# A change to a kernel

A Trainium2 kernel in raw Bass. Each change is traced through the code before it is run; then its result is given, and at the end why.

## The inputs

From the reference program:

~~~python
D_MODEL = 1024
BATCH = 1
SEQ = 512
DEPTH = 2
CHUNK = 64
N_MIXERS = 2
FOX_HEADS = 8
FOX_HEAD_DIM = D_MODEL // FOX_HEADS
Q_BLOCK = 128
RET_HEADS = 4
RET_QK_DIM = D_MODEL // RET_HEADS
RET_V_DIM = 2 * D_MODEL // RET_HEADS
D_FF = -(-8 * D_MODEL // (3 * 256)) * 256
ROPE_BASE = 10000.0
EPS = 1e-6
N_FOX_LAYERS = (DEPTH + 1) // 2
N_RET_LAYERS = DEPTH // 2
N_NSA_LAYERS = (DEPTH + N_MIXERS - 1) // N_MIXERS
N_DIFF_LAYERS = DEPTH // N_MIXERS
REL_BUCKETS = 32
REL_MAX_DIST = 128
N_BIAS_MAPS = 16
NSA_HEADS = 16
NSA_GROUPS = 4
NSA_HPG = NSA_HEADS // NSA_GROUPS
NSA_HEAD_DIM = D_MODEL // NSA_HEADS
NSA_WIDTH = NSA_HEADS * NSA_HEAD_DIM
NSA_KV = NSA_GROUPS * NSA_HEAD_DIM
CMP_BLOCK = 32
CMP_STRIDE = 16
CMP_HIDDEN = 2 * NSA_HEAD_DIM
SEL_BLOCK = 64
SEL_TOPK = 8
WINDOW = 512
NSA_QBLOCK = 64
NSA_SPLIT_SIZES = [NSA_WIDTH] + [NSA_KV] * 6 + [3 * NSA_HEADS, NSA_WIDTH]
NSA_IN = sum(NSA_SPLIT_SIZES)
DIFF_HEADS = 8
DIFF_HALF = D_MODEL // (2 * DIFF_HEADS)
def setup_inputs(seed=0):
    out = dict(first_inputs(seed))
    for name, value in second_inputs(seed + 1).items():
        if name != "x":
            out[name + "_2"] = value
    return out
def setup_inputs(seed=0):
    import zlib
    import numpy as np
    out = dict(_drawn_inputs(seed))
    spreads = {}
    factors = {}
    for name, (base, spread) in spreads.items():
        noise = np.random.default_rng([zlib.crc32(name.encode()), seed]).standard_normal(out[name].shape)
        drawn = base * np.exp(spread * noise) if base else spread * noise
        out[name] = __import__('jax').numpy.asarray(drawn.astype(out[name].dtype))
    for name, factor in factors.items():
        out[name] = (out[name] * factor).astype(out[name].dtype)
    return out
~~~

## The kernel

This version passes the check below. Parts that the changes do not touch are left out, as marked.

~~~python
import math
from contextlib import ExitStack
import numpy as np
import concourse.bass as bass
from concourse import mybir
F32 = mybir.dt.float32
F32R = mybir.dt.float32r
ACT = mybir.ActivationFunctionType
ALU = mybir.AluOpType
AX = mybir.AxisListType
S = 512
D = 1024
FF = 2816
EPS = 1e-6
NEG = -1e30
BIG = 3e38
LAMBDA_INIT = 0.8 - 0.6 * math.exp(-0.3)
BUCKET_STARTS = (16, 19, 21, 24, 27, 31, 35, 40, 46, 52, 59, 67, 77, 87, 99, 113)
def bucket(lag):
    if lag < 16:
        return lag
    return 15 + sum(lag >= b for b in BUCKET_STARTS)
# ... lines 23 to 40 left out
    seen = (p[:, None] // 64) <= (t[None, :] // 64)
# ... lines 42 to 50 left out
    def __init__(self, sem, step=1):
        self.sem, self.step, self.value = sem, step, 0
    def up(self):
        self.value += self.step
        return (self.sem, self.value)
class Queue:
    def __init__(self, engine, sem):
        self.engine = engine
        self.done = Counter(sem)
        self.waited = {}
        self.last = None
    def wait(self, *tokens):
        for t in tokens:
            if t is None:
                continue
            if isinstance(t, list):
                self.wait(*t)
                continue
            sem, value = t
            if self.waited.get(id(sem), 0) >= value:
                continue
            self.waited[id(sem)] = value
            self.engine.wait_ge(sem, value)
    def do(self, fn, *tokens):
        self.wait(*tokens)
        tok = self.done.up()
        fn(self.engine).then_inc(tok[0], 1)
        self.last = tok
        return tok
    def quiet(self, fn, *tokens):
        self.wait(*tokens)
        fn(self.engine)
    def dma(self, fn, counter, *tokens):
        self.wait(*tokens)
        tok = counter.up()
        fn(self.engine).then_inc(tok[0], 16)
        return tok
class Ring:
    def __init__(self, bufs):
        self.bufs = bufs
        self.free = [[] for _ in bufs]
        self.n = 0
    def take(self):
        i = self.n % len(self.bufs)
        self.n += 1
        return i, self.bufs[i], self.free[i]
def build(nc, I, C, out, scratch):
    ctx = ExitStack()
    with ctx:
        names = [0]
        def sem(name):
            return ctx.enter_context(nc.semaphore(name))
        def alloc(stack, name, shape, dt=F32):
            names[0] += 1
            return stack.enter_context(nc.sbuf_tensor(f"{name}_{names[0]}", shape, dt))
        pe, act, dve = Queue(nc.tensor, sem("s_pe")), Queue(nc.scalar, sem("s_act")), Queue(nc.vector, sem("s_dve"))
        pool, sp = Queue(nc.gpsimd, sem("s_pool")), Queue(nc.sync, sem("s_sp"))
        def everyone():
            return [q.last for q in (pe, act, dve, pool) if q.last]
        bank = [ctx.enter_context(nc.psum_tensor(f"bank{i}", [128, 512], F32)) for i in range(8)]
        bank_free = [[] for _ in range(8)]
        X = alloc(ctx, "x", [128, 4, D])
# ... lines 113 to 123 left out
        def load(dst, src, *tokens):
            c = misc_sems[misc_n[0] % len(misc_sems)]
            misc_n[0] += 1
            return pool.dma(lambda e: e.dma_start(dst, src), c, (c.sem, c.value) if c.value else None, *tokens)
        raw_sem = [Counter(sem(f"s_raw{i}"), 16) for i in range(4)]
        raw_ring, hl_ring = Ring(raws), Ring(hls)
        specs = []
        def tiles(w, r0, nk, c0, nc_):
            return w[r0:r0 + nk * 128, c0:c0 + nc_].rearrange("(t p) n -> p t n", p=128)
        def plan(name, r0, nk, cols):
            specs.append((name, r0, nk, cols))
        W = {
# ... lines 136 to 139 left out
        def block8(name, cols):
            nk = 1024 // sum(n for _, n in cols)
            for r0 in range(0, D, nk * 128):
                plan(name, r0, nk, cols)
        FFG = [(0, 256)] + [(256 + g * 512, 512) for g in range(5)]
        def plan_ffn(i):
            def gu(g):
                c0, n = FFG[g]
                block8(f"ffi{i}", [(c0, n)])
                block8(f"ffi{i}", [(FF + c0, n)])
            def o(g):
                c0, n = FFG[g]
                for half in range(2):
                    for r0 in range(c0, c0 + n, 256):
                        plan(f"ffo{i}", r0, 2, [(half * 512, 512)])
# ... lines 155 to 198 left out
            view = buf[:, 0:nk * width].rearrange("p (t n) -> p t n", t=nk)
            at = 0
            for c0, k in cols:
                tok = sp.dma(lambda e, a=at, c0=c0, k=k: e.dma_start(view[:, :, a:a + k], tiles(W[name], r0, nk, c0, k)),
                             raw_sem[i], free)
                at += k
            raw_done[n] = (i, buf, nk, width, tok)
        def split_next():
            n = cursor["hl"]
            if n >= len(specs):
                return
            cursor["hl"] += 1
            i, buf, nk, width, tok = raw_done.pop(n)
            j, (wh, wl), free = hl_ring.take()
            m = nk * width
            t1 = act.do(lambda e: e.activation(wh[:, 0:m], buf[:, 0:m], ACT.Copy), tok, free)
            t2 = dve.do(lambda e: e.tensor_tensor(wl[:, 0:m], buf[:, 0:m], wh[:, 0:m].bitcast(F32), ALU.subtract), t1, tok, free)
            raw_ring.free[i] = [t1, t2]
            load_raw()
            hl_done[n] = (j, wh[:, 0:m].rearrange("p (t n) -> p t n", t=nk),
                          wl[:, 0:m].rearrange("p (t n) -> p t n", t=nk), nk, [t1, t2])
        def mm(dst, lhsT, rhs, start, stop):
            return lambda e: e.matmul(dst, lhsT, rhs, start=start, stop=stop)
        def product(mode, n_rows, banks, operand, ready, width, evacuate):
            n_out = width // 128 if mode == "F" else 4
            if mode == "F" and width % 128:
                n_out = 1
            k0 = 0
            turn_late()
            while k0 < n_rows:
                j, wh, wl, nk, wtok = hl_done.pop(cursor["use"])
                cursor["use"] += 1
                first, last = k0 == 0, k0 + nk == n_rows
                for o in range(n_out):
                    if first:
                        pe.wait(bank_free[banks[o]])
                    pe.wait(wtok)
                    for k in range(nk):
                        pe.wait(ready[k0 + k] if mode == "F" else ready[k0 + k][o])
                        h, l = operand(k0 + k)
                        if mode == "F":
                            f1 = min(width, o * 128 + 128)
                            a, b = wh[:, k, o * 128:f1], wl[:, k, o * 128:f1]
                            dst = bank[banks[o]][0:f1 - o * 128, :]
                            parts = [(a, h), (a, l), (b, h)]
                        else:
                            dst = bank[banks[o]][:, 0:width]
                            hs, ls = h[:, o * 128:o * 128 + 128], l[:, o * 128:o * 128 + 128]
                            parts = [(hs, wh[:, k, :]), (hs, wl[:, k, :]), (ls, wh[:, k, :])]
                        for q, (x, y) in enumerate(parts):
                            start = first and k == 0 and q == 0
                            stop = last and k == nk - 1 and q == 2
                            fn = mm(dst, x, y, start, stop)
                            if stop or (k == nk - 1 and q == 2 and o == n_out - 1):
                                t = pe.do(fn)
                                if o == n_out - 1:
                                    hl_ring.free[j] = [t]
                            else:
                                pe.quiet(fn)
                    if last:
                        bank_free[banks[o]] = evacuate(o, bank[banks[o]], t)
                k0 += nk
                split_next()
        late = []
        def turn_late(last=3):
            while late and late[0][0] <= last:
                late.pop(0)[1]()
        held = []
        def release():
            if held:
                j, t = held.pop(0)
                hl_ring.free[j] = [t]
                split_next()
        def product_by_tile(outs, operand, ready):
            chunks = [hl_done.pop(cursor["use"] + n) for n in range(4)]
            cursor["use"] += 4
            for o in range(4):
                c, stops = 0, []
                cols = slice(o * 128, o * 128 + 128)
                for n_chunks, banks, _ in outs:
                    pe.wait(bank_free[banks[o]])
                    dst, k0 = bank[banks[o]][:, :], 0
                    for cc in range(n_chunks):
                        j, wh, wl, nk, wtok = chunks[c]
                        if c == 3:
                            turn_late(o + 1)
                        pe.wait(wtok)
                        for k in range(nk):
                            pe.wait(ready[k0 + k][o])
                            h, l = operand(k0 + k)
                            parts = [(h[:, cols], wh[:, k, :]), (h[:, cols], wl[:, k, :]), (l[:, cols], wh[:, k, :])]
                            for q, (x, y) in enumerate(parts):
                                end = k == nk - 1 and q == 2
                                fn = mm(dst, x, y, cc == 0 and k == 0 and q == 0, cc == n_chunks - 1 and end)
                                if end:
                                    t = pe.do(fn)
                                else:
                                    pe.quiet(fn)
                        if o == 3:
                            held.append((j, t))
                        k0 += nk
                        c += 1
                    stops.append(t)
                if o == 3:
                    release()
                    release()
                for (_, banks, evacuate), t in zip(outs, stops):
                    bank_free[banks[o]] = evacuate(o, bank[banks[o]], t)
            while held:
                release()
        flip = [0]
        def swap_banks():
            flip[0] ^= 1
        def banks4():
            flip[0] ^= 1
            return [0, 1, 2, 3] if flip[0] else [4, 5, 6, 7]
        def ht(k):
            return HTh[:, k, :], HTl[:, k, :]
        def project(mode, width, evacuate, operand=ht, ready=ht_ready):
            product(mode, 8, banks4(), operand, ready, width, evacuate)
        def project_by_half(evacuate):
            banks, chunks = banks4(), [hl_done.pop(cursor["use"] + n) for n in range(2)]
            cursor["use"] += 2
            for o in range(2):
                pe.wait(bank_free[banks[o]])
            for half in range(2):
                cols = slice(half * 256, half * 256 + 256)
                for c, (j, wh, wl, nk, wtok) in enumerate(chunks):
                    pe.wait(wtok)
                    for o in range(2):
                        f = slice(o * 128, o * 128 + 128)
                        for k in range(nk):
                            kk = c * nk + k
                            pe.wait(ht_ready[kk][2 * half], ht_ready[kk][2 * half + 1])
                            h, l = ht(kk)
                            dst = bank[banks[o]][:, cols]
                            for q, (x, y) in enumerate([(wh, h), (wh, l), (wl, h)]):
                                start = half == 0 and kk == 0 and q == 0
                                end = k == nk - 1 and q == 2
                                fn = lambda e: e.matmul(dst, x[:, k, f], y[:, cols], start=start,
                                                        stop=half == 1 and c == 1 and end, skip_group_check=True)
                                if end:
                                    t = pe.do(fn)
                                else:
                                    pe.quiet(fn)
                        if half == 1 and c == 1:
                            bank_free[banks[o]] = evacuate(o, bank[banks[o]], t)
                    if half == 1:
                        held.append((j, t))
                        if c == 0:
                            release()
                turn_late()
            release()
        def project_by_tile(evacuate, operand=ht, ready=ht_ready):
            product_by_tile([(4, banks4(), evacuate)], operand, ready)
        def rstd(cells, ss, scale, *tokens):
            v, r, a, out_ = cells
            t = dve.do(lambda e: e.tensor_scalar(v, ss, scale, EPS, ALU.mult, ALU.add), *tokens)
            t = act.do(lambda e: e.activation(a, v, ACT.Sqrt), t)
            t = dve.do(lambda e: e.reciprocal(r, a), t)
            t = dve.do(lambda e: e.tensor_tensor(a, r, r, ALU.mult), t)
            t = dve.do(lambda e: e.scalar_tensor_tensor(out=a, in0=a, scalar=-0.5, in1=v, op0=ALU.mult, op1=ALU.mult), t)
            t = dve.do(lambda e: e.scalar_tensor_tensor(out=out_, in0=a, scalar=1.5, in1=r, op0=ALU.add, op1=ALU.mult), t)
            return out_, t
        class Rows:
            def __init__(self, stack, gain_row, fetch=load):
                self.gain = alloc(stack, "gain", [128, D])
                self.junk = alloc(stack, "junk", [128, 512])
                self.cells = alloc(stack, "cells", [128, 4, 8])
                self.phase = everyone()
                t = fetch(self.gain[:, :], gain_row.partition_broadcast(128), self.phase)
                if fetch is load:
                    self.t_gain = pool.do(lambda e: e.tensor_scalar(self.gain[:, :], self.gain[:, :], -0.5, None, ALU.mult), t)
                else:
                    self.t_gain = act.do(lambda e: e.activation(self.gain[:, :], self.gain[:, :], ACT.Copy, scale=-0.5), t)
                self.sums = [[] for _ in range(4)]
                self.t_junk = list(self.phase)
            def squares(self, t, src, *tokens):
                if src.shape[-1] == D:
                    self.squares(t, src[:, 0:512], *tokens)
                    return self.squares(t, src[:, 512:D], *tokens)
                c = len(self.sums[t])
                tok = act.do(lambda e: e.activation(self.junk[:, :], src, ACT.Square, scale=1 / 32, accum_out=self.cells[:, t, c:c + 1]),
                             self.t_junk, *tokens)
                self.t_junk = [tok]
                self.sums[t].append(tok)
                return tok
            def root(self, t):
                v, a, r, n, o = (self.cells[:, t, c:c + 1] for c in range(2, 7))
                m0, m1 = self.cells[:, t, 0:1], self.cells[:, t, 1:2]
                t = dve.do(lambda e: e.scalar_tensor_tensor(out=v, in0=m0, scalar=EPS, in1=m1, op0=ALU.add, op1=ALU.add),
                           self.sums[t])
                t = act.do(lambda e: e.activation(a, v, ACT.Sqrt), t)
                t = dve.do(lambda e: e.reciprocal(r, a), t)
                t = dve.do(lambda e: e.scalar_tensor_tensor(out=n, in0=r, scalar=r, in1=v, op0=ALU.mult, op1=ALU.mult), t)
                t = dve.do(lambda e: e.scalar_tensor_tensor(out=o, in0=n, scalar=3.0, in1=r, op0=ALU.subtract, op1=ALU.mult), t)
                return o, t
        class IntoHT(Rows):
            def __init__(self, stack, gain_row, fetch=load):
                super().__init__(stack, gain_row, fetch)
                self.t_xn = {}
            def scale(self, t):
                r, tr = self.root(t)
                b = xn[t % 2]
                self.t_xn[t] = dve.do(lambda e: e.scalar_tensor_tensor(
                    out=b[:, :], in0=X[:, t, :], scalar=r, in1=self.gain[:, :],
                    op0=ALU.mult, op1=ALU.mult), tr, self.t_gain, x_ready[t], xn_free[t % 2])
# ... lines 406 to 424 left out
            def turn(t):
                norm.turn(t, [t, t + 4], stop[t])
# ... lines 427 to 458 left out
        def add_and_square(norm):
            def first(half, t, ps, tok):
                free = add_to_x(half)(t, ps, tok)
                norm.squares(t, X[:, t, half * 512:half * 512 + 512], free)
                return free
            return first
        def add_to_x(half):
            def evac(t, ps, tok):
                xs = X[:, t, half * 512:half * 512 + 512]
                d = dve.do(lambda e: e.tensor_tensor(xs, xs, ps[:, :], ALU.add), tok, x_ready[t])
                x_ready[t] = [d]
                return [d]
            return evac
        def pair(ps_ap, h_ap, l_ap, *tokens):
            t1 = act.do(lambda e: e.activation(h_ap, ps_ap, ACT.Copy), *tokens)
            t2 = dve.do(lambda e: e.tensor_tensor(l_ap, ps_ap, h_ap.bitcast(F32), ALU.subtract), t1, *tokens)
            return [t1, t2]
        def lag_bias(buf, row, first, n):
            return bass.AP(tensor=buf[:, :].tensor, offset=first, ap=[[row, 128], [-1, n]])
        def softmax_rows(items, trows, seconds, s_banks, t_banks, phase):
# ... lines 479 to 508 left out
            def stage_weigh(n):
                state[n] = (state[n], items[n]["weigh"](state[n]))
            def stage_join(n):
                parts, tok = state[n]
                if "join" in items[n]:
                    tok = items[n]["join"](parts, tok)
                for m, (ti, si, *_) in enumerate(parts):
                    small_free[si] = [tok]
                    if m == 1:
                        rows[1].free[ti] = [tok]
                state[n] = (parts, tok)
# ... lines 520 to 539 left out
            N = len(items)
# ... lines 541 to 553 left out
        SM = 12
        smalls = alloc(ctx, "smalls", [128, SM, 4])
        def ffn(i, make_closing, extra=None):
            with ExitStack() as stack:
# ... lines 558 to 569 left out
                    def evac_gate(f, ps, tok):
                        t = act.do(lambda e: e.activation(sg[:, f, :], ps[:, :], ACT.Silu), tok, sg_free[f])
                        sig[f] = t
                        return [t]
                    def evac_up(f, ps, tok):
                        t = dve.do(lambda e: e.tensor_tensor(pr[:, f, :], ps[:, :], sg[:, f, :], ALU.mult),
                                   tok, sig[f], pr_free[f])
                        sg_free[f] = [t]
                        h = act.do(lambda e: e.activation(ah[g % 2][:, f, :], pr[:, f, :], ACT.Copy), t, a_free[g % 2])
                        l = dve.do(lambda e: e.tensor_tensor(al[g % 2][:, f, :], pr[:, f, :],
                                                             ah[g % 2][:, f, :].bitcast(F32), ALU.subtract), h)
                        pr_free[f] = [l]
                        a_ready.setdefault(g, []).append([[h, l]] * 4)
                        return [t]
                    project_by_half(evac_gate) if g == 0 else project("F", n, evac_gate)
                    project("F", n, evac_up)
                def down(g, evac):
                    operand = lambda k: (ah[g % 2][:, k, :], al[g % 2][:, k, :])
                    if g == 5:
                        product_by_tile([(2, banks4(), evac(0)), (2, banks4(), evac(1))], operand, a_ready[g])
                        return
                    for half in range(2):
                        product("T", FFG[g][1] // 128, banks4(), operand, a_ready[g], 512, evac(half))
                    a_free[g % 2] = [pe.last]
                close = make_closing(stack)
                gate(0)
# ... lines 596 to 602 left out
        def down_from_ht(evac, operand=ht, ready=ht_ready):
            project("T", 512, evac(0), operand, ready)
            project_by_tile(evac(1), operand, ready)
        def to_norm(stack, gain_row, weights_first=False):
            norm = IntoHT(stack, gain_row)
            return closing(norm, add_and_square(norm), None, weights_first)
        t_scr = [None]
        def bias_rows(stack):
# ... lines 611 to 613 left out
            phase = everyone()
            ones_t = pool.do(lambda e: e.memset(tab[32:33, :], 1.0), phase)
            t_tab = load(tab[0:32, :], I["rel_bias_table_2"], phase)
            t_oh = load(oh[:, :], C["c_bucket"], phase)
            def products():
                rv_t = []
                for half in range(2):
                    hs = slice(half * 512, half * 512 + 512)
                    b = banks4()[3]
                    pe.wait(bank_free[b], ones_t, t_tab, t_oh)
                    t = pe.do(lambda e: e.matmul(bank[b][0:16, :], tab[:, :], oh[:, hs], start=True, stop=True))
                    d = dve.do(lambda e: e.tensor_copy(rv[:, hs], bank[b][0:16, :]), t, phase)
                    bank_free[b] = [d]
                    rv_t.append(d)
                t_scr[0] = load(scratch, rv[:, :], rv_t)
# ... lines 629 to 632 left out
        def load_x(t):
            c = Counter(sem(f"s_x{t}"), 16)
            x_ready[t] = [sp.dma(lambda e: e.dma_start(X[:, t, :], x_rows[:, t, :]), c)]
# ... lines 636 to 655 left out
        with ExitStack() as stack:
            qT = alloc(stack, "qT", [128, 8, S])
            kT = alloc(stack, "kT", [128, 8, S])
            V = alloc(stack, "V", [128, 4, D])
# ... lines 660 to 672 left out
            def evac_f(f, ps, tok):
                z, u, lg, c = lf[:, 0, :], lf[:, 1, :], lf[:, 2, :], lf[:, 3, :]
                d = dve.do(lambda e: e.tensor_scalar(z, ps[0:8, :], bf[:, 0:1], None, ALU.add), tok, t_bf, phase)
                a = act.do(lambda e: e.activation(u, z, ACT.Abs), d)
                a = act.do(lambda e: e.activation(u, u, ACT.Exp, scale=-1.0), a)
                a = act.do(lambda e: e.activation(u, u, ACT.Ln, bias=1.0), a)
                g = dve.do(lambda e: e.scalar_tensor_tensor(out=lg, in0=z, scalar=0.0, in1=u, op0=ALU.min,
                                                            op1=ALU.subtract), a)
                o = dve.do(lambda e: e.memset(z, 1.0), g)
                t_f.append(dve.do(lambda e: e.tensor_tensor_scan(c, z, lg, 0.0, ALU.mult, ALU.add), o))
                return [d]
# ... lines 684 to 699 left out
            def evac_q(base):
                def evac(f, ps, tok):
                    t = act.do(lambda e: e.activation(qT[:, base + f, :], ps[:, :], ACT.Copy, scale=128 ** -0.5), tok, phase)
                    q_ready[base + f] = t
                    return [t]
                return evac
            def evac_k(base):
                def evac(f, ps, tok):
                    t = dve.do(lambda e: e.tensor_copy(kT[:, base + f, :], ps[:, :]), tok, phase)
                    k_ready[base + f] = t
                    return [t]
                return evac
            def evac_v(half):
                def evac(t, ps, tok):
                    d = dve.do(lambda e: e.tensor_copy(V[:, t, half * 512:half * 512 + 512], ps[:, :]), tok, phase)
                    v_ready.append(d)
                    return [d]
                return evac
            def head_prepare(h):
                j = h % 2
                a = [dve.do(lambda e: e.tensor_copy(Rc[j][r:r + 8, :], ident[r:r + 8, r + h:r + h + 1].to_broadcast([8, S])),
                            t_lr, t_id, lr_free[j]) for r in (0, 32)]
                c = [pool.do(lambda e: e.tensor_scalar(Lc[j][r:r + 8, :], ident[r:r + 8, r + h:r + h + 1].to_broadcast([8, S]),
                                                       -1.0, None, ALU.mult), t_lr, t_id, lr_free[j]) for r in (64, 96)]
                lr_tok[h] = a + c + t_lr
# ... lines 725 to 736 left out
            project("T", 512, evac_v(1))
            ht_done = [pe.last]
            p_free = [list(phase) for _ in range(3)]
            o_banks = [6, 7]
            def weigh_plain(parts):
                ti, si, buf, sm, te, width = parts[0]
                r = smalls[:, si, 2:3]
                t = dve.do(lambda e: e.reciprocal(r, sm), te)
                return dve.do(lambda e: e.tensor_scalar(buf, buf, r, None, ALU.mult), t, te)
            def fox_item(h, i):
                L = 128 * (i + 1)
                def scores(ps, free):
                    if i == 1 and h < 7:
                        head_prepare(h + 1)
                    pe.wait(free, q_ready[h], k_ready[h], lr_tok[h])
                    qs = slice(i * 128, i * 128 + 128)
                    pe.quiet(lambda e: e.matmul(ps[:, 0:L], qT[:, h, qs], kT[:, h, 0:L], start=True, stop=False))
                    t = pe.do(lambda e: e.matmul(ps[:, 0:L], Lc[h % 2][:, qs], Rc[h % 2][:, 0:L], start=False, stop=True))
                    if i == 3:
                        lr_free[h % 2] = [t]
                    return t
                s = (4 * h + i) % 3
                def dst():
                    return pT[s][:, 0:i + 1, :], p_free[s]
# ... lines 761 to 781 left out
        with ExitStack() as stack:
            V = alloc(stack, "Vr", [128, 4, 2048])
# ... lines 784 to 791 left out
            DT = alloc(sub, "DT", [128, 4, S])
# ... lines 793 to 800 left out
            def evac_rope(w, base):
                dst = qk[w]
                hold = {}
                def evac(f, ps, tok):
# ... lines 805 to 813 left out
                    a1 = dve.do(lambda e: e.tensor_tensor(dst[:, n, :], ps[:, :], cos, ALU.mult), tok, t_cs, phase)
                    g0 = pool.do(lambda e: e.tensor_tensor(dst[:, n - 1, :], dst[:, n - 1, :], tb[:, 1, :], ALU.subtract), a0, s1)
                    g1 = pool.do(lambda e: e.tensor_tensor(dst[:, n, :], dst[:, n, :], tb[:, 0, :], ALU.add), a1, s0)
                    tmp_ring.free[ti] = [g0, g1]
                    qk_ready[w][n - 1], qk_ready[w][n] = g0, g1
# ... lines 819 to 821 left out
            def evac_rv(h):
                def evac(t, ps, tok):
                    d = act.do(lambda e: e.activation(V[:, t, h * 512:h * 512 + 512], ps[:, :], ACT.Copy), tok, phase)
                    v_ready[h].append(d)
                    return [d]
                return evac
# ... lines 828 to 836 left out
            def ret_scores(h):
                toks = []
                pT = pTs[h % 2]
                for j in range(4):
# ... lines 841 to 846 left out
                    d = dve.do(lambda e: e.tensor_tensor(
                        pT[j][:, j * 128:], bank[j][:, 0:n], DT[:, h, 0:n], ALU.mult), pe.last, t_dt, p_free[h % 2])
                    bank_free[j] = [d]
                    toks.append(d)
                return toks
            def normalise(h, i, tok):
# ... lines 853 to 860 left out
                d = act.do(lambda e: e.activation(V[:, i, h * 512:h * 512 + 512], bank[4 + i][:, :], ACT.Identity,
                                                  bias=nm, scale=r), tn, tr, tok, pe.last)
                bank_free[4 + i] = [d]
                y_ready[(h, i)] = d
            ahead = ret_scores(0)
            for h in range(4):
# ... lines 867 to 869 left out
                for i in (3, 2, 1, 0):
                    bi = 4 + i
                    pe.wait(bank_free[bi], v_ready[h])
                    for j in range(i + 1):
# ... lines 874 to 877 left out
                        (pe.do if j == i else pe.quiet)(f)
                    normalise(h, i, pe.last)
                p_free[h % 2] = [pe.last]
            sub.close()
            flip[0] = 0
            for k in range(2):
                xn_free[k] = everyone()
            def evac_g(h):
                def evac(t, ps, tok):
                    ti, tb, free = tmp_ring.take()
                    a = act.do(lambda e: e.activation(tb[:, 0, :], ps[:, :], ACT.Silu), tok, free)
                    ys = V[:, t, h * 512:h * 512 + 512]
                    d = dve.do(lambda e: e.tensor_tensor(ys, ys, tb[:, 0, :], ALU.mult), a, y_ready[(h, t)])
                    tmp_ring.free[ti] = [d]
                    y_ready[(h, t)] = d
                    return [a]
                return evac
            for h in range(4):
                project("T", 512, evac_g(h))
            half_free = [[pe.last], [pe.last]]
            def turn(g):
                base = (g % 2) * 4
# ... lines 900 to 913 left out
            def out_group(g):
                base = (g % 2) * 4
                operand, ready = lambda k: ht(base + k), ht_ready[base:base + 4]
                if g == 3:
                    product_by_tile([(2, banks4(), close(0)), (2, banks4(), close(1))], operand, ready)
                    return
                for half in range(2):
                    product("T", 4, banks4(), operand, ready, 512, add_to_x(half))
                half_free[g % 2] = [pe.last]
            turn(0)
            for g in range(4):
# ... lines 925 to 927 left out
        def last_norm(stack):
            fin, norm = Rows(stack, I["final_norm"]), IntoHT(stack, I["norm_pre_2"][0])
            def between(t):
                r, tr = fin.root(t)
                x_ready[t] = [dve.do(lambda e: e.scalar_tensor_tensor(
                    out=X[:, t, :], in0=X[:, t, :], scalar=r, in1=fin.gain[:, :], op0=ALU.mult, op1=ALU.mult),
                    tr, fin.t_gain, x_ready[t])]
                norm.squares(t, X[:, t, :], x_ready[t])
            return closing(norm, add_and_square(fin), between)
        ffn(1, last_norm)
        def post_norm(gain_row, pre_row, operand=ht, ready=ht_ready):
            with ExitStack() as stack:
                post = Rows(stack, gain_row)
                Y = alloc(stack, "Y", [128, 4, D])
                norm = IntoHT(stack, pre_row) if pre_row is not None else None
                def first(half, t, ps, tok):
                    q = post.squares(t, ps[:, :], tok)
                    d = dve.do(lambda e: e.tensor_tensor(Y[:, t, half * 512:half * 512 + 512], ps[:, :],
                                                         post.gain[:, half * 512:half * 512 + 512], ALU.mult),
                               q, tok, post.t_gain, post.phase)
                    y_tok[t].append(d)
                    return [q, d]
                def between(t):
                    r, tr = post.root(t)
                    x_ready[t] = [dve.do(lambda e: e.scalar_tensor_tensor(
                        out=X[:, t, :], in0=Y[:, t, :], scalar=r, in1=X[:, t, :], op0=ALU.mult, op1=ALU.add),
                        tr, y_tok[t], x_ready[t])]
                    if norm:
                        norm.squares(t, X[:, t, :], x_ready[t])
                y_tok = [[] for _ in range(4)]
                if norm:
                    down_from_ht(closing(norm, first, between), operand, ready)
                    return
                def last(half):
                    def ev(t, ps, tok):
                        free = first(half, t, ps, tok)
                        if half:
                            between(t)
                            store(t)
                        return free
                    return ev
                down_from_ht(last, operand, ready)
        hold = ExitStack()
        Q0 = alloc(hold, "qn", [128, 8, S], F32R)
        def query(h):
            return Q0[:, h, :] if h < 8 else (HTh if h < 12 else HTl)[:, h % 4, :]
        def attended(t):
            return (HTh[:, 4 + t, :], HTl[:, 4 + t, :]) if t < 4 else (Q0[:, 2 * t - 8, :], Q0[:, 2 * t - 7, :])
        o_ready = [None] * 8
        with ExitStack() as stack:
            ks = alloc(stack, "ks", [128, 4, S], F32R)
            kw = alloc(stack, "kw", [128, 4, S], F32R)
            kl = [alloc(stack, "kl", [128, 2, S], F32R) for _ in range(2)]
            V = alloc(stack, "vn", [128, 4, S])
            Z = alloc(stack, "zn", [128, 8, S])
            kcmp = alloc(stack, "kcmp", [128, 4, 32], F32R)
            kcml = alloc(stack, "kcml", [128, 4, 32], F32R)
            vcmp = alloc(stack, "vcmp", [31, 4, 64])
            gate = alloc(stack, "gate", [128, 4, 48])
            anyc = alloc(stack, "anyc", [128, 4])
            BTs = [alloc(stack, "bt", [128, 896]) for _ in range(2)]
            phase = everyone()
            t_any = load(anyc[:, :], C["c_any"], phase)
            bt_free = [list(phase), list(phase)]
            bt_tok = {}
            def load_bt(h):
                src = bass.AP(tensor=scratch.tensor, offset=scratch.offset + h * 1024, ap=[[1, 128], [1, 896]])
                bt_tok[h] = load(BTs[h % 2][:, :], src, bt_free[h % 2], t_scr[0])
            load_bt(0)
            sub = ExitStack()
            kvc = [alloc(sub, "kvc", [128, 5, S]) for _ in range(2)]
            w2 = alloc(sub, "w2", [128, 2, 128])
            pev = alloc(sub, "pev", [128, 2])
            per = Z[0:32, 5, 0:128].rearrange("p (w n) -> p w n", w=2)
            gtf = Z[0:48, 7, :]
            hid = Z[:, 6, 0:248].rearrange("p (w n) -> p w n", w=2)
            t_gtf = []
            def evac_gate(f, ps, tok):
                t_gtf.append(act.do(lambda e: e.activation(gtf, ps[0:48, :], ACT.Sigmoid), tok, phase))
                return list(t_gtf)
            q_ready = [None] * 8
            part_free = [[], []]
            def evac_nq(base):
                def evac(f, ps, tok):
                    tile, b = base + f, f % 2
                    r = 64 * (tile // 2 % 2)
                    hi, lo = (x[:, b * S:b * S + S] for x in xn)
                    a = act.do(lambda e: e.activation(hi.bitcast(F32R), ps[:, :], ACT.Copy, scale=0.125), tok, part_free[b])
                    d = dve.do(lambda e: e.scalar_tensor_tensor(out=lo, in0=ps[:, :], scalar=0.125, in1=hi, op0=ALU.mult,
                                                                op1=ALU.subtract), a, tok, part_free[b])
                    toks = []
                    for par in range(2):
                        dst = query(2 * tile + par)
                        src = slice(64 * par, 64 * par + 64)
                        toks.append(act.do(lambda e: e.activation(dst[r:r + 64, :], hi[src, :], ACT.Copy), a, tok, phase))
                        toks.append(dve.do(lambda e: e.tensor_copy(dst[64 - r:128 - r, :], lo[src, :]), d, tok, phase))
                    part_free[b] = toks
                    q_ready[tile] = toks
                    return [a, d]
                return evac
            t_kvc = [[], []]
            t_pad = []
            for w in range(2):
                t_pad.append(dve.do(lambda e: e.memset(kvc[w][64:128, 0:4, 511:512], 0.0), phase))
                t_pad.append(dve.do(lambda e: e.memset(kvc[w][:, 4, :], 0.0), phase))
            def evac_c(f, ps, tok):
                w = f // 2
                toks = []
                for g2 in range(2):
                    g = 2 * (f % 2) + g2
                    src = ps[64 * g2:64 * g2 + 64, :]
                    toks.append(act.do(lambda e, src=src, g=g: e.activation(kvc[w][0:64, g, :], src, ACT.Copy), tok, phase))
                for g2 in range(2):
                    g = 2 * (f % 2) + g2
                    src = ps[64 * g2:64 * g2 + 64, 1:512]
                    toks.append(dve.do(lambda e, src=src, g=g: e.tensor_copy(kvc[w][64:128, g, 0:511], src), tok, phase, toks[:2]))
                t_kvc[w] += toks
                return toks
            k_ready = {}
            def evac_sw(f, ps, tok):
                w = f // 2
                dst, toks = (ks, kw)[w], []
                for g2 in range(2):
                    g, own, other = 2 * (f % 2) + g2, slice(64 * g2, 64 * g2 + 64), slice(64 - 64 * g2, 128 - 64 * g2)
                    a = act.do(lambda e: e.activation(dst[own, g, :], ps[own, :], ACT.Copy), tok, phase)
                    d = dve.do(lambda e: e.tensor_tensor(kl[w][own, f % 2, :], ps[own, :], dst[own, g, :].bitcast(F32),
                                                         ALU.subtract), a, tok, phase)
                    c = dve.do(lambda e: e.tensor_copy(dst[other, g, :], dst[own, g, :].bitcast(F32)), a, phase)
                    toks += [a, d, c]
                    k_ready[(w, g)] = [a, d, c]
                return toks
            v_ready = []
            def evac_nv(t, ps, tok):
                d = dve.do(lambda e: e.tensor_copy(V[:, t, :], ps[:, :]), tok, phase)
                v_ready.append(d)
                return [d]
            z_ready = [None] * 8
            def evac_z(base, dst, extra):
                def evac(f, ps, tok):
                    t = act.do(lambda e: e.activation(dst[:, base + f, :], ps[:, :], ACT.Silu), tok, extra)
                    z_ready[base + f] = t
                    return [t]
                return evac
            t_row = [load(per[:, 0, :], I["nsa_cmp_pe_k_2"][0], phase), load(per[:, 1, :], I["nsa_cmp_pe_v_2"][0], phase)]
            t_w1, t_w2 = [], []
            for w, n in enumerate("kv"):
                t_w2.append([load(w2[:, w, c * 64:c * 64 + 64], I[f"nsa_cmp_w2_{n}_2"][0], phase) for c in range(2)])
            def load_w1(n, *tokens):
                src = I[f"nsa_cmp_w1_{n}_2"][0].rearrange("(t p) n -> p t n", p=128)
                t_w1.append([load(xn[c][:, :].rearrange("p (t n) -> p t n", t=8), src[:, 8 * c:8 * c + 8, :], *tokens)
                             for c in range(2)])
            t_pe = []
            def position_rows():
                b = banks4()[0]
                pe.wait(bank_free[b], t_row)
                for w in range(2):
                    t = pe.do(lambda e: e.transpose(bank[b][0:64, w * 32:w * 32 + 32], per[:, w, :], ident[0:32, 0:32]))
                for w in range(2):
                    src = bank[b][0:64, w * 32:w * 32 + 32]
                    t_pe.append(dve.do(lambda e: e.tensor_copy(kvc[w][0:64, 4, 0:32], src), t, t_pad))
                    t_pe.append(dve.do(lambda e: e.tensor_copy(kvc[w][64:128, 4, 0:31], src[:, 1:32]), t, t_pad))
                bank_free[b] = list(t_pe)
            def hidden(w):
                b = banks4()[0]
                pe.wait(bank_free[b], t_w1[w], t_pe, t_kvc[w], t_pad)
                for t in range(16):
                    fn = (lambda e: e.matmul(bank[b][:, 0:155].rearrange("p (g c) -> p g c", g=5), xn[t // 8][:, t % 8 * 128:t % 8 * 128 + 128],
                                             kvc[w][:, :, 2 * t:2 * t + 481:16], start=t == 0, stop=t == 15))
                    tt = pe.do(fn) if t == 15 else pe.quiet(fn)
                c1 = dve.do(lambda e: e.tensor_copy(pev[:, w:w + 1], bank[b][:, 124:125]), tt, phase)
                a = act.do(lambda e: e.activation(hid[:, w, :], bank[b][:, 0:124], ACT.Silu, bias=pev[:, w:w + 1]), c1, tt, phase)
                bank_free[b] = [a]
                return a
            project_by_tile(evac_nv)
            load_w1("k", xn_free[0], xn_free[1])
            project("F", 512, evac_c)
            position_rows()
            project("F", 512, evac_sw)
            hid_t = [hidden(0)]
            load_w1("v", pe.last)
            project("F", 48, evac_gate)
            project("F", 512, evac_z(0, Z, phase))
            hid_t.append(hidden(1))
            b = banks4()[0]
            pe.wait(bank_free[b], t_gtf)
            for t in range(4):
                fn = lambda e, t=t: e.transpose(bank[b][:, t * 48:t * 48 + 48], gtf[:, t * 128:t * 128 + 128], ident[0:48, 0:48])
                tt = pe.do(fn) if t == 3 else pe.quiet(fn)
            t_gate = dve.do(lambda e: e.tensor_copy(gate[:, :, :], bank[b][:, 0:192].rearrange("p (t n) -> p t n", t=4)), tt, phase)
            bank_free[b] = [t_gate]
# ... lines 1118 to 1132 left out
            project("F", 512, evac_z(4, Z, phase))
            part_free = [xn_free[0] + xn_free[1] + [pe.last] + t_gtf + hid_t] * 2
            project("F", 512, evac_nq(0))
            project("F", 512, evac_nq(4))
            ht_done = [pe.last]
            sub_last = everyone()
            for k in range(2):
# ... lines 1140 to 1151 left out
            def cmp_scores(h):
# ... lines 1153 to 1167 left out
                d = dve.do(lambda e: e.tensor_reduce(y[:, :, 0], x[:, :, :], AX.X, ALU.max), d, sc_free[h % 2])
                d = pool.do(lambda e: e.tensor_tensor(x[:, :, :], x[:, :, :], y[:, :, 0:1].to_broadcast([128, 4, 31]), ALU.subtract), d)
                a = act.do(lambda e: e.activation(x[:, :, :], x[:, :, :], ACT.Exp), d)
                cmp_state[h] = a
            def cmp_weigh(h):
                x, y = sc[h % 2], scs[h % 2]
                a = cmp_state[h]
                d = dve.do(lambda e: e.tensor_reduce(y[:, :, 1], x[:, :, :], AX.X, ALU.add), a)
                d = dve.do(lambda e: e.reciprocal(y[:, :, 2], y[:, :, 1]), d)
                d = pool.do(lambda e: e.tensor_tensor(y[:, :, 2], y[:, :, 2], gate[:, :, 3 * h], ALU.mult), d, t_gate)
                d = pool.do(lambda e: e.tensor_tensor(x[:, :, :], x[:, :, :], y[:, :, 2:3].to_broadcast([128, 4, 31]), ALU.mult), d, a)
                cmp_state[h] = d
            def cmp_turn(h):
                x = sc[h % 2]
                bi = t_cmp_bank
                pe.wait(bank_free[bi], cmp_state[h])
                for i in range(4):
                    fn = lambda e, i=i: e.transpose(bank[bi][0:31, i * 128:i * 128 + 128], x[:, i, :], ident[:, :])
                    t = pe.do(fn) if i == 3 else pe.quiet(fn)
                sc_free[h % 2] = [t]
                a = act.do(lambda e: e.activation(pcT[:, :], bank[bi][0:31, :], ACT.Copy), t, pc_free)
                bank_free[bi] = [a]
                cmp_state[h] = a
            t_cmp_bank = 3
            pc_free = list(phase)
            def nsa_item(h, br, i):
                g, par, tile = h // 4, h % 2, h // 2
                rows = slice(64 * par, 64 * par + 64)
                L = 128 * (i + 1)
# ... lines 1197 to 1199 left out
                def scores(ps, free):
                    if br == 0 and i == 0:
                        cmp_scores(h)
                    if br == 0 and i == 1 and h + 1 < 16:
                        load_bt(h + 1)
                    if br == 0 and i == 2:
                        cmp_weigh(h)
                    pe.wait(free, q_ready[tile], k_ready[(br, g)])
                    qs, low = slice(i * 128, i * 128 + 128), slice(64 * (g % 2), 64 * (g % 2) + 64)
                    pe.quiet(mm(ps[:, 0:L], query(h)[:, qs], kk[:, g, 0:L], True, False))
                    return pe.do(mm(ps[:, 0:L], query(h)[low, qs], kl[br][low, g // 2, 0:L], False, True))
                def weigh(parts):
                    ti, si, buf, sm, te, width = parts[0]
                    r = smalls[:, si, 2:3]
                    if br == 1 and i == 3:
                        bt_free[h % 2] = [te]
                    t = dve.do(lambda e: e.reciprocal(r, sm), te)
                    return (pool if i < 2 else dve).do(lambda e: e.tensor_scalar(
                        buf, buf, r, gate[:, i, 3 * h + 1 + br:3 * h + 2 + br], ALU.mult, ALU.mult), t, te, t_gate)
                s = (8 * h + 4 * br + i) % 3
                def dst():
                    return pT[s][:, 0:i + 1, :], p_free[s]
                def after(te):
# ... lines 1223 to 1232 left out
                    if br == 1 and i == 3:
# ... lines 1234 to 1237 left out
                        if par == 1:
# ... lines 1239 to 1243 left out
                            h1 = act.do(lambda e: e.activation(oh, pr[:, :], ACT.Copy), d, t, ht_done)
                            l1 = pool.do(lambda e: e.tensor_tensor(ol, pr[:, :], oh.bitcast(F32), ALU.subtract), h1, d, t, ht_done)
                            tag[:] = [l1]
                            o_ready[tile] = [[h1, l1]] * 4
# ... lines 1248 to 1257 left out
        with ExitStack() as stack:
            qT = alloc(stack, "qd", [128, 8, S])
            kT = alloc(stack, "kd", [128, 8, S])
            V = alloc(stack, "vd", [128, 4, D])
            Z = alloc(stack, "zd", [128, 8, S])
# ... lines 1263 to 1277 left out
            def evac_dq(base):
                def evac(f, ps, tok):
                    t = act.do(lambda e: e.activation(qT[:, base + f, :], ps[:, :], ACT.Copy, scale=0.125), tok, phase)
                    q_ready[base + f] = t
                    return [t]
                return evac
            def evac_dk(base):
                def evac(f, ps, tok):
                    t = dve.do(lambda e: e.tensor_copy(kT[:, base + f, :], ps[:, :]), tok, phase)
                    k_ready[base + f] = t
                    return [t]
                return evac
            def evac_dv(half):
                def evac(t, ps, tok):
                    d = dve.do(lambda e: e.tensor_copy(V[:, t, half * 512:half * 512 + 512], ps[:, :]), tok, phase)
                    v_ready.append(d)
                    return [d]
                return evac
# ... lines 1296 to 1318 left out
            project("F", 512, evac_dk(4))
            ht_done = [pe.last]
            bt_free = [list(phase) for _ in range(4)]
            bt_tok = {}
            def load_bt2(h):
                for m in range(2):
                    n = 2 * h + m
                    src = bass.AP(tensor=scratch.tensor, offset=scratch.offset + n * 1024 + 384, ap=[[1, 128], [1, 512]])
                    bt_tok[n] = load(BTs[n % 4][:, :], src, bt_free[n % 4])
# ... lines 1328 to 1330 left out
            def diff_item(h, i):
                L = 128 * (i + 1)
# ... lines 1333 to 1335 left out
                    def scores(ps, free):
                        if i == 0 and m == 0:
                            if h == 0:
                                load_bt2(0)
                        if i == 1 and m == 0 and h + 1 < 8:
                            load_bt2(h + 1)
                        pe.wait(free, q_ready[h], k_ready[h])
                        return pe.do(lambda e: e.matmul(ps[:, 0:L], qT[rows, h, i * 128:i * 128 + 128], kT[rows, h, 0:L],
                                                        start=True, stop=True))
                    n = 2 * h + m
                    return (L, scores, lag_bias(BTs[n % 4], 512, 127 + 128 * i, L), lambda: bt_tok[n])
                def weigh(parts):
                    (t0, s0, b0, sm0, e0, w0), (t1, s1, b1, sm1, e1, w1_) = parts
                    r0, r1 = smalls[:, s0, 2:3], smalls[:, s1, 2:3]
                    if i == 3:
                        bt_free[2 * h % 4], bt_free[(2 * h + 1) % 4] = [e0], [e1]
                    a0 = dve.do(lambda e: e.reciprocal(r0, sm0), e0)
                    a1 = dve.do(lambda e: e.reciprocal(r1, sm1), e1)
                    c = (dve if i == 3 else pool).do(lambda e: e.tensor_scalar(b0, b0, r0, None, ALU.mult), a0, e0)
                    return [c, pool.do(lambda e: e.tensor_scalar(r1, r1, lam[:, 4:5], None, ALU.mult), a1, t_lam)]
                def join(parts, tok):
                    (t0, s0, b0, sm0, e0, w0), (t1, s1, b1, sm1, e1, w1_) = parts
                    r1 = smalls[:, s1, 2:3]
                    return dve.do(lambda e: e.scalar_tensor_tensor(out=b0, in0=b1, scalar=r1, in1=b0, op0=ALU.mult, op1=ALU.add),
                                  tok, e0, e1)
                s = (4 * h + i) % 3
                def dst():
                    return pT[s][:, 0:i + 1, :], p_free[s]
# ... lines 1364 to 1392 left out
            pr = [sqb, trows[1]]
            pr_free = [[r_ for r_ in sq_free], [pe.last]]
            for k in range(8):
                bi = k
# ... lines 1397 to 1412 left out
        def store(t):
            sp.dma(lambda e: e.dma_start(out_rows[:, t, :], X[:, t, :]), outs, x_ready[t])
# ... lines 1415 to 1417 left out
NAMES = [
# ... lines 1419 to 1423 left out
def kernel(**inputs):
# ... lines 1425 to 1427 left out
    arrays, I, C = {}, {}, {}
    for name in NAMES:
        a = np.ascontiguousarray(inputs[name])
        arrays[f"in_{name}"] = a
        I[name] = nc.dram_tensor(f"in_{name}", a.shape, mybir.dt.from_np(a.dtype), kind="ExternalInput").ap()
    for name, a in constants().items():
        arrays[name] = a
        C[name] = nc.dram_tensor(name, a.shape, mybir.dt.from_np(a.dtype), kind="ExternalInput").ap()
    out = nc.dram_tensor("out_0", (1, S, D), F32, kind="ExternalOutput").ap()
    scratch = nc.dram_tensor("bias_by_lag", [16, 1024], F32, kind="Internal").ap()
# ... lines 1438 to 1441 left out
~~~

## The check

Each version is built for the chip and then run in the instruction-level simulator with its race detector on. The run must end, and the outputs must be finite and agree with the reference within bounds. A version can fail by a data race, a semaphore race, a deadlock, NaN or inf, wrong values, a read of memory that it has not written, or a refusal by the build. The simulator fills memory that was never written with NaN and refuses most reads of bytes that still belong to an earlier tile.

## Change 1, to the kernel above

~~~diff
--- before.py
+++ after.py
@@ -281,7 +281,7 @@
                     for cc in range(n_chunks):
                         j, wh, wl, nk, wtok = chunks[c]
                         if c == 3:
-                            turn_late(o + 1)
+                            turn_late(o + 2)
                         pe.wait(wtok)
                         for k in range(nk):
                             pe.wait(ready[k0 + k][o])
@@ -1028,8 +1028,8 @@
             t_kvc = [[], []]
             t_pad = []
             for w in range(2):
-                t_pad.append(dve.do(lambda e: e.memset(kvc[w][64:128, 0:4, 511:512], 0.0), phase))
-                t_pad.append(dve.do(lambda e: e.memset(kvc[w][:, 4, :], 0.0), phase))
+                t_pad.append(pool.do(lambda e: e.memset(kvc[w][64:128, 0:4, 511:512], 0.0), phase))
+                t_pad.append(pool.do(lambda e: e.memset(kvc[w][:, 4, :], 0.0), phase))
             def evac_c(f, ps, tok):
                 w = f // 2
                 toks = []
~~~

### Trace

1. The diff, hunk by hunk.
- Hunk 1, `product_by_tile`: `turn_late(o + 1)` becomes `turn_late(o + 2)` at chunk `c == 3`. It touches the list `late`, the issue order of the deferred work against the matmuls of tile `o`, and the banks and `HTh`/`HTl` tiles that this work uses.
- Hunk 2, NSA layer: the four `t_pad` memsets on `kvc[w][64:128, 0:4, 511:512]` and `kvc[w][:, 4, :]` move from `dve` to `pool`. Their tokens move from `s_dve` to `s_pool`.

2. Hunk 2, operands. Both targets are fp32 SBUF, starting at partition 64 or 0, and GpSimd `memset` on SBUF is a listed operation. No PSUM operand appears. The wait on `phase` stays, so earlier owners of these bytes are finished.

3. Hunk 2, readers of the padded bytes.
- `position_rows` writes `kvc[w][0:64, 4, 0:32]` and `kvc[w][64:128, 4, 0:31]` with `t, t_pad`, so slot 4 is overwritten only after `s_pool` passes all four tokens.
- `hidden` has `pe.wait(bank_free[b], t_w1[w], t_pe, t_kvc[w], t_pad)` before its matmuls read `kvc[w]`.
- `evac_c` does not wait on `t_pad`. It writes `[0:64, g, :]` and `[64:128, g, 0:511]` for g in 0..3, disjoint from column 511 of partitions 64..127 and from slot 4.
- Pool neighbours: `t_any`, `load_bt(0)` before, `t_row` after, all on other tensors. The two memsets per `w` are disjoint, so Q7 core skew is harmless. Pool waits only on `phase` and earlier tokens, so no cycle forms. Hunk 2 is sound.

4. Hunk 1, what the bound does. `turn_late` pops while `late[0][0] <= last`, default 3, at build time. It runs only entries already pushed. The code that pushes into `late` is left out. The printed parts are `def turn(t): norm.turn(t, [t, t + 4], stop[t])`, the dict `t_xn` filled by `scale`, and `b = xn[t % 2]` guarded by `xn_free[t % 2]`.

5. The loop by hand. Evacuations come at the end of each `o`, so at `c == 3` of tile `o` only evacuations 0..o-1 have been traced.
- o=0: bound 1 becomes 2; nothing from this product's evacuations is in `late`.
- o=1: bound 2 becomes 3; entries from evacuation 0 are possible.
- o=2: bound 3 becomes 4; o=3: bound 4 becomes 5.
- An entry with key k runs one tile earlier, but only if already pushed. Leftovers drain at a later `turn_late` call.

6. First suspicion: does an earlier turn overwrite `HTh`/`HTl` while they are still the operand? In `down_from_ht` the operand is `ht` by default, and tile `o` reads `h[:, cols]` with `cols = slice(o * 128, o * 128 + 128)`. A turn for tile t pushed by evacuation t or later has t ≤ o-1, whose columns tile `o` does not read, and it carries `stop[t]`, which by its name is tile t's stop token. For the usual `project` then `project_by_tile` order, reads of those columns were issued before that stop, and the Trainium skill, TensorE page, states that matmuls complete in program order. The overwrite thus depends on a token, not on the key.

7. Second suspicion: banks. `turn(t)` uses banks t and t+4. With two outs, tile `o` uses banks o and o+4, and `pe.wait(bank_free[banks[o]])` precedes each group. For t ≤ o-1 the pairs differ from the open group. Evacuation t has set `bank_free[t]` and `bank_free[t+4]` before any entry it pushes can pop, so the tokens seen are current at either bound.

8. Third suspicion: entries left by a previous product. In `down_from_ht`, `project("T", ...)` begins with `turn_late()`, and `down(5)` follows `product` calls that do the same. Keys up to 3 are drained. `project_by_tile(evac_nv)` follows `ffn(1, last_norm)` with no printed drain. There tile `o` waits on `ready[k0 + k][o]`, so turn t must be traced before tile t starts. A larger bound only brings that earlier. The open question is the bank: at o=0, key 2 now pops inside a group on bank 0 or 4; at o=1, key 3 pops inside bank 1 or 5. If key k means tile k, the turn uses banks 2/6 and 3/7, away from the open bank, and updates `bank_free` before tile 2 or 3 consults it. The old bound had the same shape one tile nearer. The key meaning is not printed.

9. Deadlock. An earlier turn makes PE wait on DVE and ACT tokens already traced. Every wait names an instruction traced before it, so no cycle can arise; PE may only stall.

10. Weighing. Hunk 2 is closed by the `t_pad` waits in `position_rows` and `hidden`. The riskiest new access is the earlier turn into banks t and t+4 and into `HTh`/`HTl`, guarded by `stop[t]` and `pe.wait(bank_free[banks[o]])`. The remaining risk lies in left-out lines, where an entry could pop before its `t_xn` token exists or before `xn` is rescaled. The printed lines show no fault, so the version should pass.

Verdict before the run: it passes the check (chance of passing: 66 in 100).

### Result

The version failed with a data race.

~~~text
RaceCondition: Serialization hazard (Pool instruction with Q7 core 0 writing SBUF partitions 64-79 then Pool instruction with Q7 core 4 writing SBUF partitions 64-79): the earlier instruction is Pool instruction #60 and engine Pool is only synchronized with Pool instructions through #57 when the current instruction issues; two Q7 cores both reading, or both writing, the same 16 SBUF partitions at the same time can corrupt data and hang the Pool engine (seen on trn2 hardware). Make the Pool engine wait for the earlier instruction's completion before it issues the current one.
Earlier instruction:
I-11704 :  PL Memset out=[dt.float32@kvc_96_set+164351:[[2560, 64], [512, 4]]] mode=Const constant=0  update:S[s_pool]++1
Current instruction:
I-11705 :  PL Memset out=[dt.float32@kvc_96_set+2048:[[2560, 128], [1, 512]]] mode=Const constant=0  update:S[s_pool]++1
~~~

## Trying a fix

The message pairs two Pool memsets on `kvc_96`, #60 and the current one. In #60, `kvc[w][64:128, 0:4, 511:512]`, cores are counted from start partition 64, so core 0 writes 64-79. The current one, `kvc[w][:, 4, :]`, starts at 0, so core 4 writes 64-79. Pool is synchronized with itself only through #57, because both wait on `phase` alone. Hunk 2 set this off by moving both lines to `pool`; step 3 checked disjoint bytes, but the hazard is shared partitions. The same slip sits between the second memset of `w` = 0 and the first of `w` = 1, and inside `w` = 1. Each memset must wait for the one before it. Waiting on the newest `t_pad` token covers all three neighbouring pairs and keeps the work on Pool.

~~~diff
--- before.py
+++ after.py
@@ -1029,6 +1029,6 @@
             t_pad = []
             for w in range(2):
-                t_pad.append(pool.do(lambda e: e.memset(kvc[w][64:128, 0:4, 511:512], 0.0), phase))
-                t_pad.append(pool.do(lambda e: e.memset(kvc[w][:, 4, :], 0.0), phase))
+                t_pad.append(pool.do(lambda e: e.memset(kvc[w][64:128, 0:4, 511:512], 0.0), phase, t_pad[-1:]))
+                t_pad.append(pool.do(lambda e: e.memset(kvc[w][:, 4, :], 0.0), phase, t_pad[-1:]))
             def evac_c(f, ps, tok):
                 w = f // 2
~~~

`t_pad[-1:]` is empty for the first memset and holds the preceding memset's token for the other three, so no two of them overlap. Each wait names an earlier Pool instruction, so it adds no cycle, and no semaphore or space is added. The last memset starts at partition 0, as later full-tile Pool work does. The remaining risk is the earlier turns from `turn_late(o + 2)`, whose pushing code is left out and which the first fault may have hidden. Chance of passing: 83 in 100.

The patched version passed the check.

The run confirms that the four ordered memsets and `turn_late(o + 2)` pass together, in the simulator and not on a chip; no run tested hunk 1 alone. The patch cures the fault with real completion waits on `s_pool`, and both hunks stay. It gives up the overlap between neighbouring memsets. Returning the column-511 memset to `dve` would also leave Pool only memsets that start at partition 0, but takes back part of hunk 2.

## Why change 1 failed

The rule comes from the message: two Pool instructions in which different Q7 cores both write, or both read, the same 16 partitions need a completion wait between them, even on disjoint bytes. Before the change the memsets ran on `dve`, where no Q7 cores were involved.

The Trainium skill, "GPSIMD Engine Reference", warns that consecutive Pool instructions are no barrier between cores, and gives stale reads as the result. The message reports corruption and hangs seen on trn2.

The trace in hindsight. Step 3 went wrong: "The two memsets per `w` are disjoint, so Q7 core skew is harmless." The step assumed without checking that byte overlap is the only hazard between consecutive Pool instructions. Its "Hunk 2 is sound" is false, and so is step 10's "Hunk 2 is closed by the `t_pad` waits", since those order later DVE and PE accesses, not the memsets against each other. Step 10's "The riskiest new access is the earlier turn" and "The printed lines show no fault" are false as well: the fault stands in the printed memset lines, and the patched version passed with the earlier turns kept.

Step 2 recorded "starting at partition 64 or 0" and used it only for legality. The printed code showed four back-to-back `pool.do` calls that alternate between those starts, and `Queue.do` adds no wait on `self.last`. The rule on two writers is the message's; the skill's general warning was reason to leave the step open.

The bounds in step 5 recount correctly. The trace named no second fault, only a risk in left-out lines, and the passing run showed none there.

To carry over. When work moves onto GpSimd, count the Q7 cores of each operand from its start partition. Where different cores of two Pool instructions both write, or both read, the same 16 partitions, the Pool engine must have waited for the earlier instruction's completion before it issues the later one, whether or not the two are neighbours. Disjoint columns do not remove this need.
